# A change to a kernel

A Trainium2 kernel in Tile for eight cores. Each change is traced through the code before it is run; then its result is given, and at the end why.

## The inputs

From the reference program:

~~~python
D_MODEL = 1024
BATCH = 1
SEQ = 512
DEPTH = 2
PLE_DIM = 256
HEAD_DIM = 64
CHUNK = 128
A_HEADS = 4
A_WIDTH = A_HEADS * HEAD_DIM
B_HEADS = 6
B_WIDTH = B_HEADS * HEAD_DIM
RET_THETA = 10000.0
C_HEADS = 6
C_KV_HEADS = 2
C_GROUP = C_HEADS // C_KV_HEADS
C_WIDTH = C_HEADS * HEAD_DIM
C_KV_WIDTH = C_KV_HEADS * HEAD_DIM
WINDOW = 128
ROPE_THETA = 500000.0
ROPE_DIM = HEAD_DIM // 4
MIX_WIDTH = A_WIDTH + B_WIDTH + C_WIDTH
IN_SIZES = (A_WIDTH, A_WIDTH, B_WIDTH, B_WIDTH, B_WIDTH, B_WIDTH, C_WIDTH, C_KV_WIDTH, C_KV_WIDTH)
IN_WIDTH = 2 * A_WIDTH + 4 * B_WIDTH + C_WIDTH + 2 * C_KV_WIDTH
D_FF = ((8 * D_MODEL + 3 * 256 - 1) // (3 * 256)) * 256
EPS = 1e-6
NEG_INF = -1e30
kernel_name = 'hymba_style_gmlp_retention_swa_hybrid'
_drawn_inputs = setup_float32
def setup_float32(seed: int = 0) -> dict:
    key = jax.random.key(0)
    ks = jax.random.split(key, 19)
    f32 = jnp.float32
    def nrm(k, shape, scale):
        return jax.random.normal(k, shape, f32) * scale
    def gain(k, shape):
        return 1.0 + 0.1 * jax.random.normal(k, shape, f32)
    return {
        'x': nrm(ks[0], (BATCH, SEQ, D_MODEL), 1.0),
        'p': nrm(ks[1], (DEPTH, BATCH, SEQ, PLE_DIM), 1.0),
        'norm_mix_pre': gain(ks[2], (DEPTH, D_MODEL)),
        'w_in': nrm(ks[3], (DEPTH, D_MODEL, IN_WIDTH), D_MODEL ** -0.5),
        'gmlp_ln_w': gain(ks[4], (DEPTH, A_WIDTH)),
        'gmlp_ln_b': nrm(ks[5], (DEPTH, A_WIDTH), 0.02),
        'gmlp_ws': nrm(ks[6], (DEPTH, A_HEADS, CHUNK, CHUNK), CHUNK ** -0.5),
        'gmlp_bs': 1.0 + nrm(ks[7], (DEPTH, A_HEADS, CHUNK), 0.1),
        'ret_gn_w': gain(ks[8], (DEPTH, B_WIDTH)),
        'attn_sinks': nrm(ks[9], (DEPTH, C_HEADS), 0.5),
        'w_out': nrm(ks[10], (DEPTH, MIX_WIDTH, D_MODEL), MIX_WIDTH ** -0.5),
        'norm_mix_post': gain(ks[11], (DEPTH, D_MODEL)),
        'norm_ffn_pre': gain(ks[12], (DEPTH, D_MODEL)),
        'w_ffn_in': nrm(ks[13], (DEPTH, D_MODEL, 2 * D_FF), D_MODEL ** -0.5),
        'w_ffn_out': nrm(ks[14], (DEPTH, D_FF, D_MODEL), D_FF ** -0.5),
        'norm_ffn_post': gain(ks[15], (DEPTH, D_MODEL)),
        'w_ple_gate': nrm(ks[16], (DEPTH, D_MODEL, D_MODEL), D_MODEL ** -0.5),
        'w_ple_proj': nrm(ks[17], (DEPTH, PLE_DIM, D_MODEL), PLE_DIM ** -0.5),
        'ple_norm': gain(ks[18], (DEPTH, D_MODEL)),
    }
def setup_float32(seed=0):
    import zlib
    import numpy as np
    out = dict(_drawn_inputs(seed))
    spreads = {}
    factors = {'gmlp_ln_b': 6.022, 'attn_sinks': 3.251}
    for name, (base, spread) in spreads.items():
        noise = np.random.default_rng([zlib.crc32(name.encode()), seed]).standard_normal(out[name].shape)
        drawn = base * np.exp(spread * noise) if base else spread * noise
        out[name] = jnp.asarray(drawn.astype(out[name].dtype))
    for name, factor in factors.items():
        out[name] = (out[name] * factor).astype(out[name].dtype)
    return out
def setup_inputs():
    return {k: jnp.asarray(v).astype(jnp.bfloat16) for k, v in setup_float32(0).items()}
~~~

## The kernel

This version passes the check below. Parts that the changes do not touch are left out, as marked.

~~~python
import numpy as np
import ml_dtypes
import concourse.bass as bass
from concourse import mybir
from concourse.libnrt import PhysicalAddress, get_dma_mask_from_physical, logical_to_physical_core_id
dt = mybir.dt
AF = mybir.ActivationFunctionType
OP = mybir.AluOpType
AX = mybir.AxisListType
ALL = [list(range(8))]
EPS = 1e-6
DFF = 2816
NFW = 11
DEPTHQ = 4
GC = 0.7978845608028654
def input_shard_spec():
    rows = ("core_a", "core_b")
    return {
        "x": (None, rows, None),
        "p": (None, None, rows, None),
        "gmlp_ws": (None, "hbm", None, None),
        "gmlp_bs": (None, "hbm", None),
# ... lines 23 to 28 left out
CK, SK, CQ, SQ, MP = 0, 256, 464, 848, 1088
TABW = 1216
# ... lines 31 to 56 left out
def make_consts():
    t = np.arange(128)
    msk = (t[:, None] <= t[None, :]).astype(np.float64)
    tril = 0.5 * (t[:, None] >= t[None, :])
    own = np.where(t[None, :] <= t[:, None], 0.0, -1e30)
    return np.concatenate([np.eye(128), msk, tril, own], 1).astype(ml_dtypes.bfloat16)
def low8(mask):
    return sum(1 << i for i in [i for i in range(16) if mask >> i & 1][:8])
def route(arm, rank):
    base = arm.logical - arm.logical % 8
    ph = logical_to_physical_core_id(base + rank, 0, trn_type="TRN2")
    pa = PhysicalAddress.from_phys(ph)
    return pa, get_dma_mask_from_physical(arm.pa.phys, ph)
def kernel(tc, ins, outs):
    nc = tc.nc
    bf, f32 = dt.bfloat16, dt.float32
    V, A, G, PE, SP = nc.vector, nc.scalar, nc.gpsimd, nc.tensor, nc.sync
    tabs = nc.inline_tensor(make_tables(), name="rank_tables")
    cons = nc.inline_tensor(make_consts(), name="const_tables")
    SYNC = mybir.DependencyInfo(mybir.DependencyClass.Sync, mybir.DependencyReason.DATA)
# ... lines 77 to 81 left out
    ):
        def bank(nm):
            return pp.tile([128, 512], f32, name=nm, tag="bank", bufs=6)
        def bank16(nm):
            return bank(nm)[:].bitcast(bf)
        TWO = ("x", "gp", "tt", "sl", "xT", "tz", "yo0", "yo1")
        def st(shape, nm, d=bf, bufs=None):
            return ap.tile(shape, d, name=nm, tag=nm, bufs=bufs or (2 if nm in TWO else 1))
        hist = []
        def ld(out, in_):
            i = SP.dma_start(out=out, in_=in_)
            if len(hist) >= DEPTHQ:
                tc.add_manual_dep(i.ins, hist[-DEPTHQ].ins.name, SYNC, reason="load pacing")
            hist.append(i)
            return i
        x = st([128, 1024], "x")
        SP.dma_start(out=x[:], in_=ins["x"][0])
        idt = cp.tile([128, 128], bf, name="idt")
        con = cp.tile([128, 384], bf, name="con")
        nrm = cp.tile([32, 128], bf, name="nrm")
        A.dma_start(out=idt[:], in_=cons[:, 0:128])
        A.dma_start(out=nrm[0:16, :], in_=ins["norm_mix_pre"].rearrange("l (k p) -> (l k) p", p=128))
        A.dma_start(out=nrm[16:32, :], in_=ins["norm_ffn_pre"].rearrange("l (k p) -> (l k) p", p=128))
        warm = cp.tile([128, 4], f32, name="warm")
        V.memset(warm[:, 0:2], 0.0)
        A.activation(out=warm[:, 2:4], in_=warm[:, 0:2], func=AF.Tanh)
        ident = idt[:]
        mask01, trilh, maskown = (con[:, i * 128:(i + 1) * 128] for i in range(3))
        pid = SP.partition_id()
        j = pid % 2
        def wsrc(name, l, off, step, wd, k0=0, k1=8):
            return ins[name][l, k0 * 128:k1 * 128, bass.ds(j * step + off, wd)].rearrange("(k p) n -> p k n", p=128)
        tab = cp.tile([128, TABW], bf, name="tab")
        tsrc = tabs[bass.ds(pid, 1), :, :].rearrange("a p f -> (a p) f")
        S = {}
        def load_inproj(l):
            W = {}
            W["kv"] = wp.tile([128, 8, 2, 256], bf, name="wkv", tag="wkv")
            W["ckv"] = wp.tile([128, 8, 2, 64], bf, name="wckv", tag="wckv")
            W["q"] = wp.tile([128, 8, 2, 256], bf, name="wq", tag="wq")
            W["g"] = wp.tile([128, 8, 256], bf, name="wg", tag="wg")
            W["uv"] = wp.tile([128, 8, 2, 128], bf, name="wuv", tag="wuv")
            for h in range(2):
                ld(W["kv"][:, h * 4:h * 4 + 4, 0, :], wsrc("w_in", l, 896, 192, 256, h * 4, h * 4 + 4))
                ld(W["kv"][:, h * 4:h * 4 + 4, 1, :], wsrc("w_in", l, 1280, 192, 256, h * 4, h * 4 + 4))
            ld(W["ckv"][:, :, 0, :], wsrc("w_in", l, 2432, 64, 64))
            ld(W["ckv"][:, :, 1, :], wsrc("w_in", l, 2560, 64, 64))
            if l == 0:
                ld(tab[:], tsrc)
            for h in range(2):
                ks = slice(h * 4, h * 4 + 4)
                ld(W["q"][:, ks, 0, :], wsrc("w_in", l, 512, 192, 256, h * 4, h * 4 + 4))
                ld(W["q"][:, ks, 1, :], wsrc("w_in", l, 2048, 192, 256, h * 4, h * 4 + 4))
            if l == 0:
                ld(con[:], cons[:, 128:512])
            for h in range(2):
                ks = slice(h * 4, h * 4 + 4)
                ld(W["uv"][:, ks, 0, :], wsrc("w_in", l, 0, 128, 128, h * 4, h * 4 + 4))
                ld(W["uv"][:, ks, 1, :], wsrc("w_in", l, 256, 128, 128, h * 4, h * 4 + 4))
            for h in range(2):
                ks = slice(h * 4, h * 4 + 4)
                ld(W["g"][:, ks, :], wsrc("w_in", l, 1664, 192, 256, h * 4, h * 4 + 4))
            if l == 0:
                S["ws"] = cp.tile([128, 4, 128], bf, name="ws")
                ld(S["ws"][:], ins["gmlp_ws"].rearrange("l h t s -> t (l h) s"))
            return W
        rows = wp.tile([7, 1024], bf, name="rows", tag="rows")
        def load_small():
            for nm, o, n in (("gmlp_ln_w", 0, 256), ("gmlp_ln_b", 256, 256), ("ret_gn_w", 512, 384)):
                G.dma_start(out=rows[6:7, o:o + n], in_=ins[nm].rearrange("l d -> (l d)").unsqueeze(0))
            for i, nm in enumerate(("norm_mix_post", "norm_ffn_post", "ple_norm")):
                G.dma_start(out=rows[2 * i:2 * i + 2, :], in_=ins[nm][:, :])
            S["sink"] = cp.tile([128, 6], bf, name="sink")
            G.dma_start(out=S["sink"][:], in_=ins["attn_sinks"].rearrange("l d -> (l d)").partition_broadcast(128))
            S["bs"] = cp.tile([4, 128], bf, name="bs")
            G.dma_start(out=S["bs"][:], in_=ins["gmlp_bs"].rearrange("l h t -> (l h) t"))
        def load_p():
            S["p"] = cp.tile([128, 2, 256], bf, name="pin")
            ld(S["p"][:], ins["p"][:, 0].rearrange("l t f -> t l f"))
        def load_wout(l):
            w = wp.tile([128, 4096], bf, name="wo", tag="fw", bufs=NFW)[:].rearrange("p (k n) -> p k n", k=4)
            src = ins["w_out"]
            ld(w[:, 0, :], src[l, bass.ds(j * 128, 128), :])
            ld(w[:, 1, :], src[l, bass.ds(j * 192 + 256, 128), :])
            ld(w[0:64, 2, :], src[l, bass.ds(j * 192 + 384, 64), :])
            ld(w[64:128, 2, :], src[l, bass.ds(j * 192 + 640, 64), :])
            ld(w[:, 3, :], src[l, bass.ds(j * 192 + 704, 128), :])
            return w
        GRP = [(0, 4), (4, 4), (8, 3)]
        def load_ffn(l):
            F = []
            for gi, (f0, n) in enumerate(GRP):
                wgt = wp.tile([128, 4096], bf, name=f"fg{gi}", tag="fw", bufs=NFW)[:, 0:8 * n * 128].rearrange("p (k n) -> p k n", k=8)
                wup = wp.tile([128, 4096], bf, name=f"fu{gi}", tag="fw", bufs=NFW)[:, 0:8 * n * 128].rearrange("p (k n) -> p k n", k=8)
                wdn = wp.tile([128, 4096], bf, name=f"fo{gi}", tag="fw", bufs=NFW)[:, 0:n * 1024].rearrange("p (f n) -> p f n", f=n)
                F.append((wgt, wup, wdn))
            def gu(gi, w):
                f0, n = GRP[gi]
                for q in range(0, 8, 2):
                    ld(F[gi][w][:, q:q + 2, :], wsrc("w_ffn_in", l, DFF * w + f0 * 128, 1408, n * 128, q, q + 2))
            def dn(gi):
                f0, n = GRP[gi]
                for q in range(n):
                    e = q + 1
                    ld(F[gi][2][:, q:e, :], ins["w_ffn_out"][l, (f0 + q) * 128:(f0 + e) * 128, :].rearrange("(f p) n -> p f n", p=128))
# ... lines 187 to 189 left out
        def load_ple(l):
            W = []
            for h in range(2 - l):
                w = wp.tile([128, 4096], bf, name="pg", tag="fw", bufs=NFW)[:].rearrange("p (k n) -> p k n", k=8)
                for q in range(4):
                    if l == 0:
                        src = ins["w_ple_gate"][0, q * 256:(q + 1) * 256, h * 512:(h + 1) * 512].rearrange("(k p) n -> p k n", p=128)
                    else:
                        src = wsrc("w_ple_gate", l, 0, 512, 512, q * 2, q * 2 + 2)
                    ld(w[:, q * 2:q * 2 + 2, :], src)
                W.append(w)
            return W
        def load_proj(l):
            w = wp.tile([128, 2, 1024], bf, name="pj", tag="pj")
            for k in range(2):
                ld(w[:, k, :], ins["w_ple_proj"][l, k * 128:(k + 1) * 128, :])
            return w
        V.memset(rows[:, 896:1024], 0.0)
        dconst = cp.tile([128, 256], bf, name="dconst")
        V.memset(dconst[:], 1.0)
        nh = cp.tile([128, 4], f32, name="nh")
        G.memset(nh[:], -0.5)
        ones = cp.tile([128, 128], f32, name="ones")
        G.memset(ones[:], 1.0)
        payU = cp.tile([64, 192], bf, name="payU")
        pay2 = cp.tile([128, 192], bf, name="pay2")
        G.memset(pay2[:], 0.0)
        zer = cp.tile([64, 192], bf, name="zer")
        G.memset(zer[:], 0.0)
        t2q = cp.tile([128, 384], bf, name="t2q")
        G.memset(t2q[:], 0.0)
        t2k = cp.tile([128, 256], bf, name="t2k")
# ... lines 222 to 224 left out
        WMP, WFP, PN = [None] * 2, [None] * 2, [None] * 2
        Wo = load_wout(0)
        F = load_ffn(0)
# ... lines 228 to 230 left out
        nT = cp.tile([128, 32], f32, name="nT")
        def pow_half(v, nm, n=1):
            r = st([128, n], nm, f32)
            G.tensor_tensor(out=r[:], in0=v, in1=nh[:, 0:n], op=OP.pow)
            return r
        def sum_eps(ms, eps=EPS):
            v = st([128, 1], "ve", f32, 2)
            V.scalar_tensor_tensor(out=v[:], in0=ms[:, 0:1], scalar=eps, in1=ms[:, 1:2], op0=OP.add, op1=OP.add)
            return v
        def squares(halves, scale, nm):
            ms = st([128, 2], nm, f32)
            for h, s_ in enumerate(halves):
                jk = st([128, 768], "junk")
                A.activation(out=jk[:, 0:512], in_=s_, func=AF.Square, scale=scale, accum_out=ms[:, h:h + 1])
            return ms
        def hs(t_, h):
            return t_[:, h * 512:(h + 1) * 512]
        def pair_exchange(yo):
            recv = [st([128, 512], f"recv{h}") for h in range(2)]
            with tc.collective(replica_groups=ALL, shared_outs=[recv[0][:], recv[1][:]], sems=2, alternate_barrier_sems=True) as cc:
                for arm in tc.SwitchCoreId([mybir.EngineType.Pool], n=128):
                    pa, mask = route(arm, (arm.logical % 8) ^ 1)
                    for h in range(2):
                        cc.remote_dma(recv[h][:], yo[h][:], remote_sem=cc.sems[h], pid=pa.pnc, routing_id=pa.rid, dma_engine_mask=mask)
                for h in range(2):
                    cc.wait_inc(cc.sems[h], 16, acquire=[recv[h][:]])
            return recv
        def send_and_add(acc, between, ndum):
            yo = [st([128, 512], f"yo{h}") for h in range(2)]
            for h in range(2):
                A.activation(out=yo[h][:], in_=acc[h][:], func=AF.Copy)
            recv = pair_exchange(yo)
            between()
            for h in range(2):
                PE.matmul(acc[h][:], lhsT=ident, rhs=recv[h][:], start=False, stop=True, skip_group_check=True)
            dummies(ndum)
        def start_xT_half(src, h):
            b = bank("xh")
            for k in range(4):
                kk_ = h * 4 + k
                PE.matmul(b[:, k * 128:(k + 1) * 128], lhsT=src[:, kk_ * 128:(kk_ + 1) * 128], rhs=ident, start=(k == 0), stop=False, skip_group_check=True)
            return b
        def start_xT(src):
            return [start_xT_half(src, h) for h in range(2)]
        def finish_xT(b, M, dg):
            for k in range(8):
                PE.matmul(b[k // 4][:, (k % 4) * 128:(k % 4 + 1) * 128], lhsT=M[k // 4][:, (k % 4) * 128:(k % 4 + 1) * 128], rhs=dg[:], start=False, stop=(k % 4 == 3), skip_group_check=True)
        def evac_half(dst, b, col, h):
            V.tensor_tensor(out=dst[:, h * 4:h * 4 + 4, :], in0=b[h][:].rearrange("p (k t) -> p k t", t=128), in1=nT[:, col + h * 4:col + h * 4 + 4].unsqueeze(2).to_broadcast([128, 4, 128]), op=OP.mult)
        def evac_xT(b, col):
            dst = st([128, 8, 128], "xT")
            if col is None:
                V.tensor_copy(out=dst[:, 0:4, :].rearrange("p k t -> p (k t)"), in_=b[0][:])
                A.activation(out=dst[:, 4:8, :].rearrange("p k t -> p (k t)"), in_=b[1][:], func=AF.Copy)
            else:
                evac_half(dst, b, col, 0)
                for k in range(4):
                    A.activation(out=dst[:, 4 + k, :], in_=b[1][:, k * 128:(k + 1) * 128], func=AF.Copy, scale=nT[:, col + 4 + k:col + 5 + k])
            return dst
        wsT = cp.tile([128, 4, 128], bf, name="wsT")
        def dummies(n):
            b = bank("dmy")
            for _ in range(n):
                PE.matmul(b[:, 0:256], lhsT=ident, rhs=dconst[:], start=True, stop=True, skip_group_check=True)
        pT = cp.tile([128, 4, 128], bf, name="pT")
        sinkf = cp.tile([128, 6], f32, name="sinkf")
        nsink = cp.tile([128, 6], f32, name="nsink")
        def spread(i, o, n, nm, scale=1.0, eng=None):
            t_ = cp.tile([128, n], bf, name=nm)
            for a_ in range(0, n, 512):
                e = min(n, a_ + 512)
                b = bank("spr")
                PE.matmul(b[:, 0:e - a_], lhsT=ident[0:7, i:i + 1].to_broadcast([7, 128]), rhs=rows[:, o + a_:o + e], start=True, stop=True)
                if eng is V:
                    V.tensor_copy(out=t_[:, a_:e], in_=b[:, 0:e - a_])
                else:
                    A.activation(out=t_[:, a_:e], in_=b[:, 0:e - a_], func=AF.Copy, scale=scale)
            return t_
        wm = cp.tile([128, 4, 128], bf, name="wm")
        bs5 = cp.tile([4, 128], bf, name="bs5")
        def prep(l):
            hh = slice(2 * l, 2 * l + 2)
            if l == 0:
                V.tensor_scalar(out=bs5[:], in0=S["bs"][:], scalar1=0.5, scalar2=None, op0=OP.mult)
            V.tensor_tensor(out=wm[:, hh, :], in0=S["ws"][:, hh, :], in1=trilh.unsqueeze(1).to_broadcast([128, 2, 128]), op=OP.mult)
            tp = bank16("tpw")
            for i in range(2):
                PE.transpose(out=tp[:, i * 128:(i + 1) * 128], in_=wm[:, 2 * l + i, :], identity=ident)
            V.tensor_copy(out=wsT[:, hh, :].rearrange("p a b -> p (a b)"), in_=tp[:, 0:256])
        def prep_p():
            tp = bank16("tpp_")
            for i in range(4):
                PE.transpose(out=tp[:, i * 128:(i + 1) * 128], in_=S["p"][:, i // 2, (i % 2) * 128:(i % 2 + 1) * 128], identity=ident)
            V.tensor_copy(out=pT[:].rearrange("p a b -> p (a b)"), in_=tp[:, 0:512])
        def plh_matmul(l, Pj):
            acc = pp.tile([128, 2, 512], f32, name="plp", tag="sc2", bufs=1)
            for h in range(2):
                for k in range(2):
                    PE.matmul(acc[:, h, :], lhsT=pT[:, 2 * l + k, :], rhs=Pj[:, k, h * 512:(h + 1) * 512], start=(k == 0), stop=(k == 1))
            return (acc,)
        def plh_norm(acc):
            return squares([acc[:, 0, :], acc[:, 1, :]], 2.0 / 32, "msp")
        def plh_finish(l, acc, ms):
            r = pow_half(sum_eps(ms, 4 * EPS)[:], "rp")
            plh = st([128, 1024], "plh")
            for h in range(2):
                V.scalar_tensor_tensor(out=hs(plh, h), in0=acc[:, h, :], scalar=r[:], in1=hs(PN[l], h), op0=OP.mult, op1=OP.mult)
            return plh
        def swp(t_, n):
            return t_.rearrange("p (h two e) -> p h two e", h=n, two=2)[:, :, ::-1, :]
        def unswp(t_, n):
            return t_.rearrange("p (h two e) -> p h two e", h=n, two=2)
        def norm_residual(acc, w, scale, ms_nm, r_nm, s=None):
            ms = st([128, 2], ms_nm, f32)
            jk = st([128, 768], "junk")[:, 0:512]
            A.activation(out=jk, in_=acc[0][:], func=AF.Square, scale=scale, accum_out=ms[:, 0:1])
            A.activation(out=jk, in_=acc[1][:], func=AF.Square, scale=scale, accum_out=ms[:, 1:2])
            M = [st([128, 512], f"M{h}") for h in range(2)]
            V.tensor_tensor(out=M[0][:], in0=acc[0][:], in1=hs(w, 0), op=OP.mult)
# ... lines 350 to 353 left out
            if s is None:
                V.tensor_scalar(out=dg[:], in0=ident, scalar1=r[:], scalar2=None, op0=OP.mult)
            else:
                V.tensor_scalar(out=dg[:], in0=ident, scalar1=r[:], scalar2=s, op0=OP.mult, op1=OP.mult)
            return M, r, dg
        def add_residual(M, r, base, nm, s=None):
            o = st([128, 1024], nm)
            for h in range(2):
                mr = st([128, 512], f"mr{h}")
                if s is None:
                    V.tensor_scalar(out=mr[:], in0=M[h][:], scalar1=r[:], scalar2=None, op0=OP.mult)
                else:
                    V.tensor_scalar(out=mr[:], in0=M[h][:], scalar1=r[:], scalar2=s, op0=OP.mult, op1=OP.mult)
                V.tensor_tensor(out=hs(o, h), in0=mr[:], in1=hs(base, h), op=OP.add)
            return o
        order = tc.manual_schedule(engines={mybir.EngineType.PE, mybir.EngineType.DVE, mybir.EngineType.Activation})
        order.__enter__()
        tpn = bank16("tpn")
        PE.transpose(out=tpn[:, 0:32], in_=nrm[:], identity=ident[0:32, 0:32])
        V.tensor_copy(out=nT[:], in_=tpn[:, 0:32])
        bx = start_xT(x)
        def kv_proj(p1, xT, W, k):
            PE.matmul(p1[:].rearrange("p (a b) -> p a b", a=2)[:, :, 0:192], lhsT=xT[:, k, :], rhs=W["kv"][:, k, :, 0:192], start=(k == 0), stop=(k == 7), skip_group_check=True)
        def ckv_proj(p1, xT, W, k):
            PE.matmul(p1[:].rearrange("p (a b) -> p a b", a=2)[:, :, 192:256], lhsT=xT[:, k, :], rhs=W["ckv"][:, k, :, :], start=False, stop=(k == 7), skip_group_check=True)
        for l in range(2):
            if l == 0:
                xT = st([128, 8, 128], "xT")
                evac_half(xT, bx, 0, 0)
                evac_half(xT, bx, 0, 1)
                ms = squares([hs(x, 0), hs(x, 1)], 1.0 / 32, "ms1")
                r1 = pow_half(sum_eps(ms)[:], "r1")
                V.tensor_copy(out=sinkf[:], in_=S["sink"][:])
                V.tensor_scalar(out=nsink[:], in0=S["sink"][:], scalar1=-1.0, scalar2=None, op0=OP.mult)
                dummies(3)
                p1 = bank("p1")
                for k in range(8):
                    kv_proj(p1, xT, Win, k)
                for k in range(8):
                    ckv_proj(p1, xT, Win, k)
            raw1 = st([128, 512], "raw1")
            A.activation(out=raw1[:, 0:256], in_=p1[:, 0:256], func=AF.Copy, scale=r1[:])
            A.activation(out=raw1[:, 256:512], in_=p1[:, 256:512], func=AF.Copy, scale=r1[:])
            kk = st([128, 256], "kk")
            V.tensor_tensor(out=unswp(t2k[:, 0:192], 3), in0=swp(raw1[:, 0:192], 3), in1=unswp(tab[:, SK:SK + 192], 3), op=OP.mult)
            V.tensor_tensor(out=unswp(t2k[:, 192:208], 1), in0=swp(raw1[:, 192:208], 1), in1=unswp(tab[:, SK + 192:SK + 208], 1), op=OP.mult)
            t1k = st([128, 256], "t1k")
            V.tensor_tensor(out=t1k[:], in0=raw1[:, 0:256], in1=tab[:, CK:CK + 256], op=OP.mult)
            V.tensor_tensor(out=kk[:], in0=t1k[:], in1=t2k[:], op=OP.add)
            vv = raw1[:, 256:512]
            V.tensor_copy(out=pay2[:, 0:64], in_=vv[:, 192:256])
            gm = {}
            def gmlp_proj(k0, k1):
                pz = bank("puv") if k0 == 0 else gm["pz"]
                for k in range(k0, k1):
                    PE.matmul(pz[:, 0:256].rearrange("p (a b) -> p a b", a=2), lhsT=xT[:, k, :], rhs=Win["uv"][:, k, :, :], start=(k == 0), stop=(k == 7))
                gm["pz"] = pz
            def gmlp_a1():
                gm["uv"] = uv = st([128, 256], "uv")
                A.activation(out=uv[:], in_=gm["pz"][:, 0:256], func=AF.Copy, scale=r1[:])
                sq = st([128, 256], "sq")
                A.activation(out=sq[:], in_=uv[:], func=AF.Square, scale=0.044715 ** 0.5)
                gm["sq"] = sq
            def gmlp_a2():
                uv, sq = gm["uv"], gm["sq"]
                gm["inn"] = inn = st([128, 256], "inn")
                V.scalar_tensor_tensor(out=inn[:], in0=sq[:], scalar=1.0, in1=uv[:], op0=OP.add, op1=OP.mult)
            def gmlp_b_act():
                gm["th"] = th = st([128, 256], "th")
                A.activation(out=th[:], in_=gm["inn"][:], func=AF.Tanh, scale=GC)
            def gmlp_b_dve():
                gm["g2"] = g2 = st([128, 256], "g2")
                V.scalar_tensor_tensor(out=g2[:], in0=gm["th"][:], scalar=1.0, in1=gm["uv"][:], op0=OP.add, op1=OP.mult)
            def gmlp_b2():
                g2 = gm["g2"]
                sta = st([128, 2, 6], "sta", f32)
                gm["mva"] = mva = st([128, 2, 2], "mva", f32)
                for h in range(2):
                    V.bn_stats(out=sta[:, h, :], in_=g2[:, 128 + h * 64:192 + h * 64])
                for h in range(2):
                    V.bn_aggr(out=mva[:, h, :], in_=sta[:, h, :])
                va = st([128, 2], "va", f32)
                V.tensor_scalar(out=va[:], in0=mva[:, :, 1], scalar1=4 * EPS, scalar2=None, op0=OP.add)
                gm["ra"] = pow_half(va[:], "ra", 2)
                gm["dv"] = dv = st([128, 2, 64], "dv")
                V.tensor_tensor(out=dv[:], in0=g2[:, 128:256].rearrange("p (h e) -> p h e", h=2), in1=mva[:, :, 0:1].to_broadcast([128, 2, 64]), op=OP.subtract)
                V.tensor_tensor(out=dv[:].rearrange("p h e -> p (h e)"), in0=dv[:].rearrange("p h e -> p (h e)"), in1=S["lnw"][:, l * 128:(l + 1) * 128], op=OP.mult)
            def gmlp_c():
                dv, ra = gm["dv"], gm["ra"]
                V.tensor_tensor(out=dv[:], in0=dv[:], in1=ra[:].unsqueeze(2).to_broadcast([128, 2, 64]), op=OP.mult)
                vn = st([128, 128], "vn")
                V.tensor_tensor(out=vn[:], in0=dv[:].rearrange("p h e -> p (h e)"), in1=S["lnb"][:, l * 128:(l + 1) * 128], op=OP.add)
                gm["pm"] = pm = bank("pm")
                for h in range(2):
                    i = 2 * l + h
                    PE.matmul(pm[:, h * 64:(h + 1) * 64], lhsT=wsT[:, i, :], rhs=vn[:, h * 64:(h + 1) * 64], start=True, stop=False, skip_group_check=True)
                    PE.matmul(pm[:, h * 64:(h + 1) * 64], lhsT=bs5[:], rhs=ident[0:4, i:i + 1].to_broadcast([4, 64]), start=False, stop=True, skip_group_check=True)
            def gmlp_d():
                V.tensor_tensor(out=yall[:, 0:128], in0=gm["pm"][:, 0:128], in1=gm["g2"][:, 0:128], op=OP.mult)
            def gate_proj(k0, k1):
                p3 = bank("p3") if k0 == 0 else gm["p3"]
                gm["p3"] = p3
                for k in range(k0, k1):
                    PE.matmul(p3[:, 0:192], lhsT=xT[:, k, :], rhs=Win["g"][:, k, 0:192], start=(k == 0), stop=(k == 7))
            def gate_a():
                gm["raw3"] = raw3 = st([128, 192], "raw3")
                A.activation(out=raw3[:], in_=gm["p3"][:, 0:192], func=AF.Copy, scale=r1[:])
                gm["G1"] = G1 = st([128, 192], "G1")
                G.tensor_tensor(out=G1[:], in0=raw3[:], in1=S["gn"][:, l * 192:(l + 1) * 192], op=OP.mult)
            def gate_t():
                gm["tg"] = tg = st([128, 192], "tg")
                A.activation(out=tg[:], in_=gm["raw3"][:], func=AF.Tanh, scale=0.5)
            def gate_b():
                gm["G2"] = G2 = st([128, 3, 64], "G2")
                V.scalar_tensor_tensor(out=G2[:].rearrange("p h e -> p (h e)"), in0=gm["tg"][:], scalar=1.0, in1=gm["G1"][:], op0=OP.add, op1=OP.mult)
            p2 = bank("p2")
            def q_proj(k0, k1):
                for k in range(k0, k1):
                    PE.matmul(p2[:, 0:384].rearrange("p (a b) -> p a b", a=2), lhsT=xT[:, k, :], rhs=Win["q"][:, k, :, 0:192], start=(k == 0), stop=(k == 7))
            sc2 = pp.tile([128, 2, 512], f32, name="sc2", tag="sc2", bufs=1)
            def masks():
                for i, m_ in enumerate((maskown, tab[:, MP:MP + 128])):
                    PE.matmul(sc2[:, i, 0:384].rearrange("p (h s) -> p h s", h=3), lhsT=ident, rhs=m_.unsqueeze(1).to_broadcast([128, 3, 128]), start=True, stop=False, skip_group_check=True)
            raw2 = st([128, 384], "raw2")
            if l == 0:
                S["lnw"] = spread(6, 0, 256, "lnw")
                S["lnb"] = spread(6, 256, 256, "lnb")
                S["gn"] = spread(6, 512, 384, "gn", 0.5)
            else:
                q_proj(0, 8)
                A.activation(out=raw2[:], in_=p2[:, 0:384], func=AF.Copy, scale=r1[:])
                masks()
            pu = bank("pu")
            for h in range(3):
                PE.matmul(pu[0:64, h * 64:(h + 1) * 64], lhsT=kk[:, h * 64:(h + 1) * 64], rhs=vv[:, h * 64:(h + 1) * 64], start=True, stop=True, skip_group_check=True)
            tpk = bank16("tpk")
            PE.transpose(out=tpk[:, 256:384], in_=kk[:, 128:256], identity=ident)
            PE.transpose(out=tpk[0:64, 0:128], in_=kk[:, 0:64], identity=ident)
# ... lines 492 to 496 left out
            with tc.collective(replica_groups=ALL, shared_outs=[rU[:], rK[:]], sems=1, alternate_barrier_sems=True) as cc:
                (rs,) = cc.sems
                for arm in tc.SwitchCoreId([mybir.EngineType.Pool], n=128):
                    me = arm.logical % 8
                    for d in (1, 2, 3):
                        tg_ = (me + 2 * d) % 8
                        pa, mask = route(arm, tg_)
                        src = payU if me // 2 < tg_ // 2 else zer
                        cc.remote_dma(rU[:, d - 1, :], src[:], remote_sem=rs, pid=pa.pnc, routing_id=pa.rid, dma_engine_mask=low8(mask))
                        if d == 1:
                            cc.remote_dma(rK[:], pay2[:], remote_sem=rs, pid=pa.pnc, routing_id=pa.rid, dma_engine_mask=low8(mask))
                cc.wait_inc(rs, 32, acquire=[rU[:], rK[:]])
            kT = st([64, 384], "kT")
            A.activation(out=kT[:], in_=tpk[0:64, 0:384], func=AF.Copy)
            if l == 0:
                WMP[0] = spread(0, 0, 1024, "wmp0")
                q_proj(0, 8)
                A.activation(out=raw2[:], in_=p2[:, 0:384], func=AF.Copy, scale=r1[:])
                masks()
                gmlp_proj(0, 4)
            else:
                gmlp_proj(0, 8)
                gate_proj(0, 4)
                gmlp_a1()
            V.tensor_tensor(out=unswp(t2q[:, 0:192], 3), in0=swp(raw2[:, 0:192], 3), in1=unswp(tab[:, SQ:SQ + 192], 3), op=OP.mult)
            rc = raw2[:, 192:384].rearrange("p (h e) -> p h e", h=3)
            tq_ = t2q[:, 192:384].rearrange("p (h e) -> p h e", h=3)
            ts_ = tab[:, SQ + 192:SQ + 240].rearrange("p (h e) -> p h e", h=3)
# ... lines 525 to 529 left out
            v3 = lambda t_: t_.rearrange("p (a h e) -> p a h e", a=2, h=3)
            V.tensor_tensor(out=qq[:].rearrange("p h a e -> p a h e"), in0=v3(t1q[:]), in1=v3(t2q[:]), op=OP.add)
            sc_rhs = ((0, pay2[64:128, 64:192]), (1, rK[64:128, 64:192]))
            tpq = bank16("tpq")
# ... lines 534 to 536 left out
            V.tensor_copy(out=qT[:], in_=tpq[:, 0:384])
            if l == 1:
                gmlp_a2()
                gate_proj(4, 8)
                gate_a()
                gate_t()
            psb = bank("psb")
            def c_scores(i):
                for h in range(3):
                    PE.matmul(sc2[:, i, h * 128:(h + 1) * 128], lhsT=qT[64:128, h * 128:(h + 1) * 128], rhs=sc_rhs[i][1], start=False, stop=(h == 2), skip_group_check=True)
            c_scores(0)
            for h in range(3):
                PE.matmul(psb[:, h * 128:(h + 1) * 128], lhsT=kT[:, h * 128:(h + 1) * 128], rhs=qT[0:64, h * 128:(h + 1) * 128], start=True, stop=True, skip_group_check=True)
            c_scores(1)
            if l == 0:
                gmlp_proj(4, 8)
                gmlp_a1()
            else:
                gmlp_b_act()
            snk, nsk = sinkf[:, l * 3:l * 3 + 3], nsink[:, l * 3:l * 3 + 3]
# ... lines 557 to 560 left out
            scT = st([128, 3, 128], "scT")
            V.tensor_tensor(out=scT[:], in0=psb[:, 0:384].rearrange("p (a b) -> p a b", a=3), in1=mask01.unsqueeze(1).to_broadcast([128, 3, 128]), op=OP.mult)
            ds_ = st([128, 3], "dsk", f32)
            V.tensor_tensor(out=ds_[:], in0=snk, in1=nm[:], op=OP.add)
            po = bank("po")
            for h in range(3):
                for c_ in range(3):
                    PE.matmul(po[:, h * 64:(h + 1) * 64], lhsT=qT[0:64, h * 128:(h + 1) * 128], rhs=rU[:, c_, h * 64:(h + 1) * 64], start=(h == 0 and c_ == 0), stop=False, skip_group_check=True)
            if l == 0:
                gmlp_a2()
                gate_proj(0, 8)
            den = st([128, 9], "den", f32)
            pexp = st([128, 3, 2, 128], "pexp")
            for h in range(3):
                A.activation(out=pexp[:, h], in_=sc2[:, :, h * 128:(h + 1) * 128], func=AF.Exp, bias=nm[:, h:h + 1], accum_out=den[:, h:h + 1])
                if l == 0 and h == 0:
                    gmlp_b_act()
            A.activation(out=den[:, 6:9], in_=ds_[:], func=AF.Exp)
            if l == 0:
                gate_a()
            else:
                dummies(4)
            for h in range(3):
                PE.matmul(po[:, h * 64:(h + 1) * 64], lhsT=scT[:, h, :], rhs=vv[:, h * 64:(h + 1) * 64], start=False, stop=True, skip_group_check=True)
            if l == 0:
                prep(0)
            gmlp_b_dve()
            gmlp_b2()
            stb = st([128, 3, 6], "stb", f32)
            mvb = st([128, 3, 2], "mvb", f32)
            for h in range(3):
                V.bn_stats(out=stb[:, h, :], in_=po[:, h * 64:(h + 1) * 64])
            for h in range(3):
                V.bn_aggr(out=mvb[:, h, :], in_=stb[:, h, :])
            vb = st([128, 3], "vb", f32)
            V.tensor_scalar(out=vb[:], in0=mvb[:, :, 1], scalar1=EPS, scalar2=None, op0=OP.add)
            rb3 = pow_half(vb[:], "rb3", 3)
            yall = st([128, 512], "yall")
            tpa, tpb = bank16("tpa"), bank16("tpb")
            pTs = st([128, 6, 128], "pTs")
            for h in range(3):
                for s_ in range(2):
                    dst = tpb[:, s_ * 128:s_ * 128 + 128] if h == 2 else tpa[:, (h * 2 + s_) * 128:(h * 2 + s_) * 128 + 128]
                    PE.transpose(out=dst, in_=pexp[:, h, s_, :], identity=ident)
                if h < 2:
                    dummies(1)
            A.activation(out=pTs[:, 0:4, :].rearrange("p a b -> p (a b)"), in_=tpa[:, 0:512], func=AF.Copy)
            A.activation(out=pTs[:, 4:6, :].rearrange("p a b -> p (a b)"), in_=tpb[:, 0:256], func=AF.Copy)
            if l == 0:
                gate_t()
            gmlp_c()
            gate_b()
            dummies(2)
            om = st([128, 3, 64], "om")
            V.tensor_tensor(out=om[:], in0=po[:, 0:192].rearrange("p (h e) -> p h e", h=3), in1=mvb[:, :, 0:1].to_broadcast([128, 3, 64]), op=OP.subtract)
            V.tensor_tensor(out=den[:, 3:6], in0=den[:, 0:3], in1=den[:, 6:9], op=OP.add)
            rd = st([128, 3], "rd", f32)
            V.reciprocal(out=rd[:], in_=den[:, 3:6])
            gmlp_d()
            V.tensor_tensor(out=om[:], in0=om[:], in1=rb3[:].unsqueeze(2).to_broadcast([128, 3, 64]), op=OP.mult)
            V.tensor_tensor(out=yall[:, 128:320].rearrange("p (h e) -> p h e", h=3), in0=om[:], in1=gm["G2"][:], op=OP.mult)
            pc = bank("pc")
            for h in range(3):
                PE.matmul(pc[:, h * 64:(h + 1) * 64], lhsT=pTs[:, h * 2, :], rhs=vv[:, 192:256], start=True, stop=False, skip_group_check=True)
                PE.matmul(pc[:, h * 64:(h + 1) * 64], lhsT=pTs[:, h * 2 + 1, :], rhs=rK[:, 0:64], start=False, stop=True, skip_group_check=True)
            V.tensor_tensor(out=yall[:, 320:512].rearrange("p (h e) -> p h e", h=3), in0=pc[:, 0:192].rearrange("p (h e) -> p h e", h=3), in1=rd[:].unsqueeze(2).to_broadcast([128, 3, 64]), op=OP.mult)
            dummies(2)
            yT = st([128, 4, 128], "yT")
            tpy = bank16("tpy")
            for i in range(4):
                PE.transpose(out=tpy[:, i * 128:(i + 1) * 128], in_=yall[:, i * 128:(i + 1) * 128], identity=ident)
            V.tensor_copy(out=yT[:].rearrange("p a b -> p (a b)"), in_=tpy[:, 0:512])
            dummies(2)
            acc = [bank("oa"), bank("ob")]
            for h in range(2):
# ... lines 636 to 640 left out
            def between1():
                if l == 0:
                    WFP[0] = spread(2, 0, 1024, "wfp0", eng=V)
                else:
                    WFP[1] = spread(3, 0, 1024, "wfp1", eng=V)
                    plh_mm.extend(plh_matmul(1, Pj))
            plh_mm = []
            send_and_add(acc, between1, 8)
            M, r2, dg = norm_residual(acc, WMP[l], 1.0 / 32, "ms2", "r2")
            finish_xT(bx, M, dg)
            xT2 = evac_xT(bx, 16 + l * 8)
# ... lines 652 to 670 left out
            def ffn_mm(gi, w):
                f0, n = GRP[gi]
                b = gps[gi, w] = bank("pgu")
                for half in range(2):
                    for f in range(n):
                        for k in range(half * 4, half * 4 + 4):
                            PE.matmul(b[:, f * 128:(f + 1) * 128], lhsT=F[gi][w][:, k, f * 128:(f + 1) * 128], rhs=xT2[:, k, :], start=(k == 0 and f == 0), stop=(k == 7), skip_group_check=True)
            def ffn_act(gi):
                f0, n = GRP[gi]
                w_ = n * 128
                gp = st([128, 512], "gp")
                V.tensor_tensor(out=gp[:, 0:w_].rearrange("p (f t) -> p f t", t=128), in0=gps[gi, 0][:, 0:w_].rearrange("p (f t) -> p f t", t=128), in1=sc_[0][:].unsqueeze(1).to_broadcast([128, n, 128]), op=OP.mult)
                tt = st([128, 512], "tt")
                A.activation(out=tt[:, 0:w_], in_=gp[:, 0:w_], func=AF.Tanh, scale=0.5)
                sl = st([128, 512], "sl")
                V.scalar_tensor_tensor(out=sl[:, 0:w_], in0=tt[:, 0:w_], scalar=1.0, in1=gp[:, 0:w_], op0=OP.add, op1=OP.mult)
                sls[gi] = sl
            def ffn_mul(gi):
                w_ = GRP[gi][1] * 128
                a_ = st([128, 512], f"aT{gi}")
                V.tensor_tensor(out=a_[:, 0:w_], in0=sls[gi][:, 0:w_], in1=gps[gi, 1][:, 0:w_], op=OP.mult)
                aT[gi] = a_
            def ffn_out(gi):
                f0, n = GRP[gi]
                for h in range(2):
                    for f in range(n):
                        PE.matmul(acc[h][:], lhsT=aT[gi][:, f * 128:(f + 1) * 128], rhs=F[gi][2][:, f, h * 512:(h + 1) * 512], start=(gi == 0 and f == 0), stop=(gi == 2 and f == n - 1), skip_group_check=True)
# ... lines 698 to 706 left out
            ffn_mm(1, 1)
            ffn_mul(1)
            ffn_out(0)
            if l == 0:
                prep_p()
                plh_mm.extend(plh_matmul(l, Pj))
                prep(1)
                WMP[1] = spread(1, 0, 1024, "wmp1")
            pla = plh_mm[0]
            msp = plh_norm(pla)
            ffn_mm(2, 1)
            ffn_mul(2)
            ffn_out(1)
# ... lines 720 to 727 left out
            def between2():
                PN[l] = spread(4 + l, 0, 1024, f"pn{l}")
                got.append(plh_finish(l, pla, msp))
                dummies(4)
            send_and_add(acc, between2, 8)
            (plh,) = got
# ... lines 734 to 736 left out
            xT3 = evac_xT(bx, None)
            V.tensor_tensor(out=xpp[:], in0=x2[:], in1=plh[:], op=OP.add)
            xp = add_residual(M, r4, xpp, "x2", sc_[1][:, 1:2])
            if l == 0:
# ... lines 741 to 745 left out
                def xq(q):
                    for k in (2 * q, 2 * q + 1):
                        PE.matmul(xb[k // 4][:, (k % 4) * 128:(k % 4 + 1) * 128], lhsT=x[:, k * 128:(k + 1) * 128], rhs=ident, start=(k % 4 == 0), stop=False, skip_group_check=True)
                    V.tensor_tensor(out=xT_n[:, 2 * q:2 * q + 2, :], in0=xb[q // 2][:, (q % 2) * 256:(q % 2) * 256 + 256].rearrange("p (k t) -> p k t", t=128), in1=nT[:, 8 + 2 * q:10 + 2 * q].unsqueeze(2).to_broadcast([128, 2, 128]), op=OP.mult)
                def proj_q(q):
                    for k in (2 * q, 2 * q + 1):
                        kv_proj(p1n, xT_n, Win, k)
                        ckv_proj(p1n, xT_n, Win, k)
# ... lines 754 to 778 left out
            else:
                evf = [wp.tile([128, 4096], bf, name=f"evf{h}", tag="fw", bufs=NFW)[:, 0:2048].rearrange("p (k n) -> p k n", k=8) for h in range(2)]
# ... lines 781 to 803 left out
~~~

## The check

Each version is built for the chip and then run in the instruction-level simulator with its race detector on. The run must end, and the outputs must be finite and agree with the reference within bounds. A version can fail by a data race, a semaphore race, a deadlock, NaN or inf, wrong values, a read of memory that it has not written, or a refusal by the build. The simulator fills memory that was never written with NaN and refuses most reads of bytes that still belong to an earlier tile. Tile gives a tile its slot at its first write; tiles of one tag take their slots in the order in which the code first writes them, while other ready work may be reordered; a deadlock over slots is found when the kernel is built.

## Change 1, to the kernel above

~~~diff
--- before.py
+++ after.py
@@ -138,12 +138,12 @@
                 ks = slice(h * 4, h * 4 + 4)
                 ld(W["uv"][:, ks, 0, :], wsrc("w_in", l, 0, 128, 128, h * 4, h * 4 + 4))
                 ld(W["uv"][:, ks, 1, :], wsrc("w_in", l, 256, 128, 128, h * 4, h * 4 + 4))
+            if l == 0:
+                S["ws"] = cp.tile([128, 4, 128], bf, name="ws")
+                ld(S["ws"][:], ins["gmlp_ws"].rearrange("l h t s -> t (l h) s"))
             for h in range(2):
                 ks = slice(h * 4, h * 4 + 4)
                 ld(W["g"][:, ks, :], wsrc("w_in", l, 1664, 192, 256, h * 4, h * 4 + 4))
-            if l == 0:
-                S["ws"] = cp.tile([128, 4, 128], bf, name="ws")
-                ld(S["ws"][:], ins["gmlp_ws"].rearrange("l h t s -> t (l h) s"))
             return W
         rows = wp.tile([7, 1024], bf, name="rows", tag="rows")
         def load_small():
@@ -308,15 +308,16 @@
             return t_
         wm = cp.tile([128, 4, 128], bf, name="wm")
         bs5 = cp.tile([4, 128], bf, name="bs5")
-        def prep(l):
+        def prep_a(l):
             hh = slice(2 * l, 2 * l + 2)
-            if l == 0:
-                V.tensor_scalar(out=bs5[:], in0=S["bs"][:], scalar1=0.5, scalar2=None, op0=OP.mult)
             V.tensor_tensor(out=wm[:, hh, :], in0=S["ws"][:, hh, :], in1=trilh.unsqueeze(1).to_broadcast([128, 2, 128]), op=OP.mult)
+        def prep_b(l):
             tp = bank16("tpw")
             for i in range(2):
                 PE.transpose(out=tp[:, i * 128:(i + 1) * 128], in_=wm[:, 2 * l + i, :], identity=ident)
-            V.tensor_copy(out=wsT[:, hh, :].rearrange("p a b -> p (a b)"), in_=tp[:, 0:256])
+            return tp
+        def prep_c(l, tp):
+            V.tensor_copy(out=wsT[:, 2 * l:2 * l + 2, :].rearrange("p a b -> p (a b)"), in_=tp[:, 0:256])
         def prep_p():
             tp = bank16("tpp_")
             for i in range(4):
@@ -385,6 +386,7 @@
                 r1 = pow_half(sum_eps(ms)[:], "r1")
                 V.tensor_copy(out=sinkf[:], in_=S["sink"][:])
                 V.tensor_scalar(out=nsink[:], in0=S["sink"][:], scalar1=-1.0, scalar2=None, op0=OP.mult)
+                V.tensor_scalar(out=bs5[:], in0=S["bs"][:], scalar1=0.5, scalar2=None, op0=OP.mult)
                 dummies(3)
                 p1 = bank("p1")
                 for k in range(8):
@@ -423,7 +425,8 @@
                 A.activation(out=th[:], in_=gm["inn"][:], func=AF.Tanh, scale=GC)
             def gmlp_b_dve():
                 gm["g2"] = g2 = st([128, 256], "g2")
-                V.scalar_tensor_tensor(out=g2[:], in0=gm["th"][:], scalar=1.0, in1=gm["uv"][:], op0=OP.add, op1=OP.mult)
+                for E, a_ in ((V, 128), (G, 0)):
+                    E.scalar_tensor_tensor(out=g2[:, a_:a_ + 128], in0=gm["th"][:, a_:a_ + 128], scalar=1.0, in1=gm["uv"][:, a_:a_ + 128], op0=OP.add, op1=OP.mult)
             def gmlp_b2():
                 g2 = gm["g2"]
                 sta = st([128, 2, 6], "sta", f32)
@@ -435,6 +438,8 @@
                 va = st([128, 2], "va", f32)
                 V.tensor_scalar(out=va[:], in0=mva[:, :, 1], scalar1=4 * EPS, scalar2=None, op0=OP.add)
                 gm["ra"] = pow_half(va[:], "ra", 2)
+            def gmlp_b3():
+                g2, mva = gm["g2"], gm["mva"]
                 gm["dv"] = dv = st([128, 2, 64], "dv")
                 V.tensor_tensor(out=dv[:], in0=g2[:, 128:256].rearrange("p (h e) -> p h e", h=2), in1=mva[:, :, 0:1].to_broadcast([128, 2, 64]), op=OP.subtract)
                 V.tensor_tensor(out=dv[:].rearrange("p h e -> p (h e)"), in0=dv[:].rearrange("p h e -> p (h e)"), in1=S["lnw"][:, l * 128:(l + 1) * 128], op=OP.mult)
@@ -465,7 +470,7 @@
                 A.activation(out=tg[:], in_=gm["raw3"][:], func=AF.Tanh, scale=0.5)
             def gate_b():
                 gm["G2"] = G2 = st([128, 3, 64], "G2")
-                V.scalar_tensor_tensor(out=G2[:].rearrange("p h e -> p (h e)"), in0=gm["tg"][:], scalar=1.0, in1=gm["G1"][:], op0=OP.add, op1=OP.mult)
+                G.scalar_tensor_tensor(out=G2[:].rearrange("p h e -> p (h e)"), in0=gm["tg"][:], scalar=1.0, in1=gm["G1"][:], op0=OP.add, op1=OP.mult)
             p2 = bank("p2")
             def q_proj(k0, k1):
                 for k in range(k0, k1):
@@ -482,7 +487,6 @@
             else:
                 q_proj(0, 8)
                 A.activation(out=raw2[:], in_=p2[:, 0:384], func=AF.Copy, scale=r1[:])
-                masks()
             pu = bank("pu")
             for h in range(3):
                 PE.matmul(pu[0:64, h * 64:(h + 1) * 64], lhsT=kk[:, h * 64:(h + 1) * 64], rhs=vv[:, h * 64:(h + 1) * 64], start=True, stop=True, skip_group_check=True)
@@ -509,12 +513,13 @@
             kT = st([64, 384], "kT")
             A.activation(out=kT[:], in_=tpk[0:64, 0:384], func=AF.Copy)
             if l == 0:
-                WMP[0] = spread(0, 0, 1024, "wmp0")
                 q_proj(0, 8)
                 A.activation(out=raw2[:], in_=p2[:, 0:384], func=AF.Copy, scale=r1[:])
                 masks()
+                WMP[0] = spread(0, 0, 1024, "wmp0")
                 gmlp_proj(0, 4)
             else:
+                masks()
                 gmlp_proj(0, 8)
                 gate_proj(0, 4)
                 gmlp_a1()
@@ -540,6 +545,9 @@
                 gate_proj(4, 8)
                 gate_a()
                 gate_t()
+                gate_b()
+            else:
+                prep_a(0)
             psb = bank("psb")
             def c_scores(i):
                 for h in range(3):
@@ -567,8 +575,12 @@
                 for c_ in range(3):
                     PE.matmul(po[:, h * 64:(h + 1) * 64], lhsT=qT[0:64, h * 128:(h + 1) * 128], rhs=rU[:, c_, h * 64:(h + 1) * 64], start=(h == 0 and c_ == 0), stop=False, skip_group_check=True)
             if l == 0:
+                tpw = prep_b(0)
                 gmlp_a2()
                 gate_proj(0, 8)
+            else:
+                gmlp_b_dve()
+                dummies(5)
             den = st([128, 9], "den", f32)
             pexp = st([128, 3, 2, 128], "pexp")
             for h in range(3):
@@ -578,14 +590,10 @@
             A.activation(out=den[:, 6:9], in_=ds_[:], func=AF.Exp)
             if l == 0:
                 gate_a()
-            else:
-                dummies(4)
             for h in range(3):
                 PE.matmul(po[:, h * 64:(h + 1) * 64], lhsT=scT[:, h, :], rhs=vv[:, h * 64:(h + 1) * 64], start=False, stop=True, skip_group_check=True)
-            if l == 0:
-                prep(0)
-            gmlp_b_dve()
-            gmlp_b2()
+            if l == 1:
+                gmlp_b2()
             stb = st([128, 3, 6], "stb", f32)
             mvb = st([128, 3, 2], "mvb", f32)
             for h in range(3):
@@ -595,6 +603,11 @@
             vb = st([128, 3], "vb", f32)
             V.tensor_scalar(out=vb[:], in0=mvb[:, :, 1], scalar1=EPS, scalar2=None, op0=OP.add)
             rb3 = pow_half(vb[:], "rb3", 3)
+            if l == 0:
+                gmlp_b_dve()
+                gmlp_b2()
+                prep_c(0, tpw)
+            gmlp_b3()
             yall = st([128, 512], "yall")
             tpa, tpb = bank16("tpa"), bank16("tpb")
             pTs = st([128, 6, 128], "pTs")
@@ -608,22 +621,23 @@
             A.activation(out=pTs[:, 4:6, :].rearrange("p a b -> p (a b)"), in_=tpb[:, 0:256], func=AF.Copy)
             if l == 0:
                 gate_t()
-            gmlp_c()
-            gate_b()
-            dummies(2)
-            om = st([128, 3, 64], "om")
-            V.tensor_tensor(out=om[:], in0=po[:, 0:192].rearrange("p (h e) -> p h e", h=3), in1=mvb[:, :, 0:1].to_broadcast([128, 3, 64]), op=OP.subtract)
+                gate_b()
             V.tensor_tensor(out=den[:, 3:6], in0=den[:, 0:3], in1=den[:, 6:9], op=OP.add)
             rd = st([128, 3], "rd", f32)
             V.reciprocal(out=rd[:], in_=den[:, 3:6])
-            gmlp_d()
+            dummies(3)
+            pc = bank("pc")
+            for h in range(3):
+                PE.matmul(pc[:, h * 64:(h + 1) * 64], lhsT=pTs[:, h * 2, :], rhs=vv[:, 192:256], start=True, stop=False, skip_group_check=True)
+                PE.matmul(pc[:, h * 64:(h + 1) * 64], lhsT=pTs[:, h * 2 + 1, :], rhs=rK[:, 0:64], start=False, stop=True, skip_group_check=True)
+            for h in range(3):
+                A.activation(out=yall[:, 320 + h * 64:384 + h * 64], in_=pc[:, h * 64:(h + 1) * 64], func=AF.Copy, scale=rd[:, h:h + 1])
+            om = st([128, 3, 64], "om")
+            V.tensor_tensor(out=om[:], in0=po[:, 0:192].rearrange("p (h e) -> p h e", h=3), in1=mvb[:, :, 0:1].to_broadcast([128, 3, 64]), op=OP.subtract)
+            gmlp_c()
             V.tensor_tensor(out=om[:], in0=om[:], in1=rb3[:].unsqueeze(2).to_broadcast([128, 3, 64]), op=OP.mult)
             V.tensor_tensor(out=yall[:, 128:320].rearrange("p (h e) -> p h e", h=3), in0=om[:], in1=gm["G2"][:], op=OP.mult)
-            pc = bank("pc")
-            for h in range(3):
-                PE.matmul(pc[:, h * 64:(h + 1) * 64], lhsT=pTs[:, h * 2, :], rhs=vv[:, 192:256], start=True, stop=False, skip_group_check=True)
-                PE.matmul(pc[:, h * 64:(h + 1) * 64], lhsT=pTs[:, h * 2 + 1, :], rhs=rK[:, 0:64], start=False, stop=True, skip_group_check=True)
-            V.tensor_tensor(out=yall[:, 320:512].rearrange("p (h e) -> p h e", h=3), in0=pc[:, 0:192].rearrange("p (h e) -> p h e", h=3), in1=rd[:].unsqueeze(2).to_broadcast([128, 3, 64]), op=OP.mult)
+            gmlp_d()
             dummies(2)
             yT = st([128, 4, 128], "yT")
             tpy = bank16("tpy")
@@ -710,7 +724,8 @@
             if l == 0:
                 prep_p()
                 plh_mm.extend(plh_matmul(l, Pj))
-                prep(1)
+                prep_a(1)
+                prep_c(1, prep_b(1))
                 WMP[1] = spread(1, 0, 1024, "wmp1")
             pla = plh_mm[0]
             msp = plh_norm(pla)
~~~

### Trace

1. The diff, hunk by hunk.
 - `load_inproj`: the `gmlp_ws` load moves ahead of the two `W["g"]` loads on the SP queue (tile `ws`).
 - `prep` splits into `prep_a` (DVE, `wm`), `prep_b` (PE, bank `tpw`) and `prep_c` (DVE, `wsT`).
 - `bs5` scaling moves to the l == 0 prologue.
 - `gmlp_b_dve`: `g2[:, 128:256]` on DVE, `g2[:, 0:128]` on Pool.
 - `gmlp_b2` loses the `dv` lines to the new `gmlp_b3`.
 - `gate_b` moves from DVE to Pool (`G2`).
 - `masks()` at l == 1 moves below the first collective. At l == 0 `WMP[0]` moves below `masks()`.
 - `gate_b` at l == 1 and `prep_a(0)` at l == 0 are placed before `psb`.
 - `prep_b(0)` comes before `gate_proj`; at l == 1 `gmlp_b_dve` and `dummies(5)` stand there, and `dummies(4)` goes.
 - At l == 0 `gmlp_b_dve`, `gmlp_b2` and `prep_c(0, tpw)` come after `rb3`; `gmlp_b3` follows for both layers.
 - The tail is reordered: `pc` before `om` and `gmlp_c`; `yall[:, 320:512]` is written by three ACT copies; `gmlp_d` is last.
 - At l == 0 in the FFN, `prep(1)` becomes `prep_a(1)` then `prep_c(1, prep_b(1))`.

2. Load order. Does the earlier `ld(S["ws"][:], ...)` wait on compute? Each `ld` after the first four adds a wait on `hist[-DEPTHQ]`, the load four earlier. At l == 0 the targets are fresh tiles, so the chain runs forward along SP. `g` lands one load later, and `gate_proj(0, 8)` reads it through a tracked dependency. This closes with `i = SP.dma_start(...)` pacing only against earlier entries.

3. `bs5`. Who writes `S["bs"]` before the new read? `load_small` assigns `S["sink"]` and then `S["bs"]` in one body. The line just above the new one already reads `S["sink"][:]`, so the dictionary entry exists at trace time, and the DMA is a tracked write. `bs5` is a `cp` tile made before the loop, and it is now written once. Its readers are in `gmlp_c` of both layers, so layer 1 still finds its value.

4. `wm` and `wsT`. For l = 0, `hh` is 0:2: `prep_a(0)` writes `wm[:, 0:2]`, `prep_b(0)` reads `wm[:, 0]` and `wm[:, 1]`, and `prep_c` writes `wsT[:, 0:2]`. The reader is `lhsT=wsT[:, i, :]` with i = 0, 1 in `gmlp_c`, coded after `prep_c(0, tpw)`. For l = 1 the indices are 2:4 and all three calls run in the layer 0 FFN, before layer 1. `trilh` lies in `con`, loaded before `ws`. The name `tpw` is bound and used only under l == 0. Every half has its writer.

5. Bank slots around `tpw`, tag `bank` with six slots. PE, DVE and ACT keep code order under `manual_schedule`. Could PE need a slot held by `tpw` whose DVE read waits on that PE work?
 - Assume the worst for `bx`, whose later handling is in left-out lines: two slots held throughout. Live then are two for `bx`, `psb`, `po`, `tpw` and `p3`, which is six.
 - `psb` frees with the DVE `scT` line, ahead of these. `puv` frees with ACT's `gmlp_a1`, coded before. `tpq` frees with `qT`.
 - The next new bank is `tpa`. `psb`'s slot serves it; `p3` frees at `gate_a`, before any `tpa` reader on ACT.
 - DVE reaches `prep_c` through `bn_stats` on `po`, `rb3`'s input, `gmlp_b_dve` and `gmlp_b2`. None reads `tpa` or `tpb`. `bn_stats` needs the second `po` matmuls, which precede `tpa` on PE.
 There is no cycle.

6. The tail's banks. The order is now `dmy`, `pc`, `pm`, `dmy`, `tpy`, with `po` held until `om`.
 - `pc` needs `pTs`, from ACT copies of `tpa` and `tpb`, which frees both banks.
 - DVE computes `rd` from `den`, written by ACT exponentials before the `pTs` copies. ACT then reads `pc` with `rd`; no DVE instruction ahead of `rd` needs `pc`.
 - `pm` needs `vn`, from `dv` and `ra`; DVE's earlier `om` needs only `po` and `mvb`.
 Live at most: two possible `bx` slots, `po`, `pc`, `pm`, one `dmy`. `po` frees at `om`, which precedes `gmlp_c`. It closes.

7. The ACT writes of `yall`. Columns 320:384, 384:448 and 448:512 from h = 0, 1, 2 cover the old 320:512. `rd[:, h:h + 1]` is an fp32 [128, 1] scale, the kind the Trainium skill's ScalarE page allows as a per-partition pointer. The input is PSUM, the output SBUF. DVE writes 0:128 and 128:320, disjoint. The four `tpy` transposes then read all 512 columns, all written. The earlier `yall` tile has its last readers in layer 0's transposes.

8. Could ACT read `pc` while PE writes the same bank? The six `pc` matmuls are coded before the three copies, and Tile serializes such a same-bank pair of two engines within one tile. PE's next write, `pm`, has its own bank tile. The Trainium skill's PSUM page makes same bank and quadrant by two engines the collision condition; separate live tiles avoid it.

9. Pool operands in `gmlp_b_dve` and `gate_b`. Is any in PSUM, which the Trainium skill forbids to GpSimd? `th`, `uv`, `g2`, `tg`, `G1` and `G2` all come from `st`, hence `ap`, and ACT writes the raw ones from PSUM into SBUF first. The dtypes are bf16 and the scalar is an immediate 1.0. Shapes: `g2` halves [128, 128]; `G2` rearranged to [128, 192] against [128, 192]. The skill does not list which two-op instructions Pool accepts, so legality of `scalar_tensor_tensor` there remains a residual risk.

10. Values of `g2`. The loop gives V columns 128:256 and G columns 0:128, together 256. `bn_stats` reads 128:192 and 192:256, DVE's half; `gmlp_d` reads 0:128, Pool's half, through a tracked dependency. Both writers use the same formula. `G1` then `G2` are both Pool, same partitions per core, and the dependency is tracked.

11. Can Pool block itself? `G1`, `G2` and `rb3` need data from DVE and ACT that follow the first collective's receipts. The second collective sends `yo`, which comes after `yall`, hence after `G2`. At l == 1 `gate_b` follows `gate_t`, coded before it. Pool's work is a forward chain.

12. Moved `masks()`. At l == 1 the first write of `sc2` now follows `kT`; `c_scores(0)` with `start=False` is still later on PE. Its single slot was last `plp` of layer 0, whose last reader is `plh_finish` in `between2`. At l == 0 `masks` still precedes `c_scores`; the two `spr` banks of `WMP[0]` are evacuated by ACT in order, and `p2` frees at `raw2`.

13. Layer 1's earlier `gmlp_b_dve`. `th` comes from `gmlp_b_act`, coded on ACT before the exponentials, and `inn` from `gmlp_a2`, earlier on DVE. `dummies(5)` takes one bank and PE alone releases it. `gmlp_b2` still follows `g2`, and `gmlp_b3` reads `gm["mva"]` set there.

14. Weighing. No unordered access, slot cycle, unwritten read or changed formula was found. The riskiest new accesses are the Pool `scalar_tensor_tensor` calls, closed for memory by SBUF tiles such as `gm["th"] = th = st([128, 256], "th")`, and the long-held `tpw`, closed by `prep_c(0, tpw)` needing nothing from `tpa`. The forecast is a pass, with a build refusal of the Pool instruction as the main remaining doubt.

Verdict before the run: it passes the check (chance of passing: 85 in 100).

### Result

The version was refused by the build.

~~~text
ValueError: I-968: Engine Pool is invalid for TensorScalarPtr instruction. Must be DVE. A scalar_tensor_tensor runs only on the Vector engine (DVE), and the compiler refuses the program. Use nc.vector.scalar_tensor_tensor
~~~

## Trying a fix

Step 9 left this open. Pool's `TensorScalarPtr` in I-968 comes from `E.scalar_tensor_tensor`, whose pair `(G, 0)` selects Pool; `G.scalar_tensor_tensor` in `gate_b`, traced later, puts the same instruction on Pool. The change set both. DVE must issue these operations; the new column split and placements can stay.

~~~diff
--- before.py
+++ after.py
@@ -426,5 +426,5 @@
             def gmlp_b_dve():
                 gm["g2"] = g2 = st([128, 256], "g2")
-                for E, a_ in ((V, 128), (G, 0)):
+                for E, a_ in ((V, 128), (V, 0)):
                     E.scalar_tensor_tensor(out=g2[:, a_:a_ + 128], in0=gm["th"][:, a_:a_ + 128], scalar=1.0, in1=gm["uv"][:, a_:a_ + 128], op0=OP.add, op1=OP.mult)
             def gmlp_b2():
@@ -471,5 +471,5 @@
             def gate_b():
                 gm["G2"] = G2 = st([128, 3, 64], "G2")
-                G.scalar_tensor_tensor(out=G2[:].rearrange("p h e -> p (h e)"), in0=gm["tg"][:], scalar=1.0, in1=gm["G1"][:], op0=OP.add, op1=OP.mult)
+                V.scalar_tensor_tensor(out=G2[:].rearrange("p h e -> p (h e)"), in0=gm["tg"][:], scalar=1.0, in1=gm["G1"][:], op0=OP.add, op1=OP.mult)
             p2 = bank("p2")
             def q_proj(k0, k1):
~~~

Both illegal calls now run on DVE with unchanged formulas and columns. The new risk is DVE's fixed order: layer 0 `gate_b` waits for ACT's `gate_t` behind the `pTs` copies, but `prep_c` has already released `tpw`, and those transposes need no later DVE work. Layer 1 waits only for earlier ACT and Pool work. No tile is added. A fault hidden by the build refusal or in left-out lines remains possible; a pass is likely. Chance of passing: 89 in 100.

The patched version passed the check.

The run confirms that with both calls on DVE the version builds and passes; the patched version was not run on a chip. The patch cures the fault and gives up the Pool share of `g2` and of the gate: both halves of `g2` are now issued by DVE one after the other, and `gate_b` is back on DVE at its new places. The two edits ran together, so neither was tested alone.

## Why change 1 failed

The deciding rule comes from the build: a `scalar_tensor_tensor` runs only on the Vector engine, wherever its operands lie. Either of the two Pool calls would be enough for the refusal. Before the change both functions issued it on `V`, which kept them legal.

On a chip. The build refuses this version, so no program exists and nothing reaches a chip.

The trace in hindsight. Step 9 asked the deciding question and left it open; step 14 weighed it too lightly. Step 9 checked memory, dtype and shape of the Pool operands, wrote that legality of `scalar_tensor_tensor` there "remains a residual risk", and step 14 then forecast a pass over it. The printed code gave a warning sign: every `scalar_tensor_tensor` in the printed part of the passing kernel is on `V`, while `G` computes there only with `tensor_tensor` and `memset`. That pattern does not prove the rule, but it shows no passing precedent for the new engine.

Step 6 lists at most six live banks under an assumed hold of `bx`; the patched version keeps that bank order and passes, so no second fault shows there. Step 11 is too broad where it says that the data for `G1` and `G2` follow the first collective's receipts: in layer 1 the printed `gate_proj`, `gate_a`, `gate_t` and `gate_b` read neither `rU` nor `rK` and stand ahead of `c_scores(1)`. Its conclusion that Pool's work is a forward chain does not need that claim.

To carry over. When a change moves an instruction to another engine, directly or through a loop variable such as `E`, check that the engine accepts that very instruction; SBUF operands and fitting shapes do not settle it, and `scalar_tensor_tensor` is accepted on the Vector engine only.
